# A change to a kernel

A Trainium2 kernel in raw Bass. Each change is traced through the code before it is run; then its result is given, and at the end why.

## The inputs

From the reference program:

~~~python
D_MODEL = 1024
BATCH = 1
SEQ = 256
DEPTH = 2
MEM_TOKENS = 256
GRID_W = 64
A_HEADS = 4
A_HEAD_DIM = D_MODEL // 8
A_WIDTH = A_HEADS * A_HEAD_DIM
A_CONV = 5
A_CHUNK = 128
B_HEADS = 8
B_HEAD_DIM = D_MODEL // 16
B_WIDTH = B_HEADS * B_HEAD_DIM
NA_ROWS = 8
NA_COLS = 16
C_HEADS = 8
C_HEAD_DIM = D_MODEL // 16
C_WIDTH = C_HEADS * 2 * C_HEAD_DIM
Q_BLOCK = 128
X_HEADS = 4
X_HEAD_DIM = D_MODEL // X_HEADS
FFN_HIDDEN = -(-8 * D_MODEL // (3 * 256)) * 256
ROPE_THETA = 10000.0
LN_EPS = 1e-5
DEEPNORM_ALPHA = (2 * DEPTH) ** 0.25
DEEPNORM_BETA = (8 * DEPTH) ** -0.25
N_EVEN = (DEPTH + 1) // 2
N_ODD = DEPTH // 2
EVEN_IN = 4 * A_WIDTH + 4 * A_HEADS + 3 * B_WIDTH
STATE_NEG = -1e30
CTX_LEN = 256
HEAD_DIM = 64
GROUP_W = D_MODEL // 4
N_HEADS = GROUP_W // HEAD_DIM
N_KV_HEADS = N_HEADS // 2
GQ = N_HEADS // N_KV_HEADS
KV_W = N_KV_HEADS * HEAD_DIM
IN_W = 5 * GROUP_W + 2 * (GROUP_W + 2 * KV_W)
SHORT_CONV = 3
CONF_CONV = 31
WINDOW = 128
N_EXPERTS = 16
EPS = 1e-6
def setup_inputs(seed=0):
    out = dict(first_inputs(seed))
    for name, value in second_inputs(seed + 1).items():
        if name != "x":
            out[name + "_2"] = value
    return out
def setup_inputs(seed=0):
    import zlib
    import numpy as np
    out = dict(_drawn_inputs(seed))
    spreads = {}
    factors = {'even_rpb': 8.0,
     'odd_lambda': 7.376,
     'odd_subln_g': 7.491,
     'ada_b_2': 3.68,
     'norm1_g_2': 8.0,
     'norm2_g_2': 45.183,
     'conv_b_b_2': 64.0,
     'conv_ln_g_2': 200.0,
     'conv_ln_b_2': 200.0,
     'sink_2': 8.0,
     'q_norm_g_2': 189.024,
     'k_norm_g_2': 64.0,
     'final_g_2': 200.0,
     'conv_b_w_2': 3.478}
    for name, (base, spread) in spreads.items():
        noise = np.random.default_rng([zlib.crc32(name.encode()), seed]).standard_normal(out[name].shape)
        drawn = base * np.exp(spread * noise) if base else spread * noise
        out[name] = __import__('jax').numpy.asarray(drawn.astype(out[name].dtype))
    for name, factor in factors.items():
        out[name] = (out[name] * factor).astype(out[name].dtype)
    return out
~~~

## The kernel

This version passes the check below. Parts that the changes do not touch are left out, as marked.

~~~python
import math
from contextlib import ExitStack
import numpy as np
import concourse.bass as bass
from concourse import mybir
F32 = mybir.dt.float32
F32R = mybir.dt.float32r
ALU = mybir.AluOpType
ACT = mybir.ActivationFunctionType
AX = mybir.AxisListType
P = 128
D = 1024
# ... lines 13 to 21 left out
C_HEADS = 8
# ... lines 23 to 38 left out
UK, UN = 4, 512
RING = 12
MEM_HI, X_HI, HI_AT, HI_SLOTS, RAW_AT, RAW_SLOTS = 0, 1, 2, 4, 6, 6
# ... lines 42 to 56 left out
EVENTS = ("const_in", "ident_in", "cols_in", "gate_b_in", "gate_w_in", "sink_in", "x_in", "mem_in", "ctx_in", "nab_in", "ln_row_in", "final_row_in", "xT", "proj",
          "var", "rstd", "x_ready", "x2", "conv", "silu", "gate_abs", "gate_exp", "gate_ln1", "gate_ln",
          "gate_rows", "gate_cols", "decay", "decay_exp", "nmax", "probs", "probs_exp",
          "probsT", "oT", "rope_out", "sq", "rms", "hid", "lam_in", "lam_sums", "lam_exps", "zero", "ssq", "sc_silu",
          "mods_rows", "mods", "diag", "gates_bc", "u_in", "uconv", "u_norm", "yb", "xhat", "hT", "aff_exp", "w_hi", "w_lo", "xT_hi", "y_hi", "y_lo", "h_full", "h_hi", "gate_w_hi",
          "aff", "top", "out_dma", "ab_in", "logit_max", "router_in", "gbc_free", "u_in2", "uvar", "ssq2", "short", "ssq_act")
def weight_plan(w):
    units = []
    def block(key, mat, n0, n1, kc=KC):
        m = mat.rearrange("(c p) n -> p c n", p=P)
        for h in range(0, kc, UK):
            units.append((key + (h // UK,), m[:, h:min(h + UK, kc), n0:n1]))
    def matrix(key, mat, kc=KC):
# ... lines 70 to 75 stand in the diff
    matrix(("even_out",), w["even_w_out"][0])
    for layer in range(DEPTH):
        if layer == 1:
            matrix(("odd_in",), w["odd_w_in"][0])
# ... lines 80 to 95 stand in the diff
            block(("in2", layer, b), w["w_in_2"][layer], n0, n1)
        matrix(("out2", layer), w["w_out_2"][layer])
        units.append((("experts", layer), None))
    return units
def experts_per_group(layer):
    return 2 if layer == 0 else 4
def moe_units(layer):
    g = experts_per_group(layer)
# ... lines 104 to 113 left out
    def mark(self, kind, key, n=1):
        self.count[kind] = self.count.get(kind, 0) + n
        assert (kind, key) not in self.seen, (kind, key)
# ... lines 117 to 119 left out
def build(nc, w, out, table, stop=None):
    marks = Marks(table)
    units = weight_plan(w)
    first2 = [key[0] for key, _ in units].index("in2")
    split_units = [u for u in range(first2) if units[u][0][0] != "ada"]
    place = {u: i for i, u in enumerate(split_units)}
    unit_at, n = {}, 0
    for key, _ in units:
        unit_at[key] = n
        n += 1 if key[0] != "experts" else len(moe_units(key[1])) * (NE // experts_per_group(key[1]))
    with ExitStack() as ctx:
# ... lines 131 to 138 left out
        ring, ring_r = both("ring", [P, RING, UK, UN])
# ... lines 140 to 200 left out
        dvar = area(6144, C_HEADS, SEQ)
# ... lines 202 to 219 left out
        mods_rows = [con("mlmask")[:, 256:768], con("sel4")]
# ... lines 221 to 245 left out
        raw_in = [sem(f"raw_in{i}") for i in range(RAW_SLOTS)]
# ... lines 247 to 250 left out
        def signal(kind, key, n=1):
            marks.mark(kind, key, n)
            return S[kind], n
        def after(kind, key):
            return S[kind], marks.value(kind, key)
        def slot_of(u):
            if u < first2:
                return RAW_AT + u % RAW_SLOTS, raw_in[u % RAW_SLOTS], 16 * (u // RAW_SLOTS + 1)
            v = u - first2
            return v % RING, ring_in[v % RING], 16 * (v // RING + 1)
        def hi_of(u):
            return ring_r[:, HI_AT + place[u] % HI_SLOTS]
# ... lines 263 to 266 left out
        def full(key):
            b, n = fills[key]
            return bank_full[b], n
        def freed(key):
            return bank_free[fills[key][0]], 1
        def bank_of(key):
            return bank[fills[key][0]]
# ... lines 274 to 292 left out
        def block2_units(layer):
            us = []
            for s in range(2 if layer == 0 else 1):
                for kind in range(2):
                    for h in range(N_HEADS):
                        kv = h // 2
                        tok = [0, SEQ] if s == 0 else [SEQ]
                        us.append(unit(f"mix{layer}", len(us), [half(qk, 4 * kind + h // 2, h % 2, SEQ * s)],
# ... lines 301 to 305 left out
            return us
# ... lines 307 to 312 left out
        def mem_units(layer):
            return [unit(f"mem{layer}", h, [qT[:, 2 * h, :], qT[:, 2 * h + 1, :]],
                         [[kT[:, 2 * h, :], kT[:, 2 * h + 1, :]]], X_HD ** -0.5,
                         [v_rows[:, kb, X_HD * h:X_HD * h + X_HD] for kb in range(2)],
                         [(y1T[:, 2 * h, :], 0), (y1T[:, 2 * h + 1, :], 0)], parts=[(x_hi[:, c], y1_lo[:, c]) for c in (2 * h, 2 * h + 1)]) for h in range(X_HEADS)]
        @block.tensor
        def _(pe):
            def open_bank(key, b):
                fills[key] = (b, filled[b] + 1)
                if filled[b]:
                    pe.wait_ge(bank_free[b], filled[b])
                filled[b] += 1
                return bank[b]
            dense = [0]
            def dense_bank(key):
                dense[0] += 1
                return open_bank(key, dense[0] % 4)
            def weights(key):
                slot, loaded, n = slot_of(unit_at[key])
                pe.wait_ge(loaded, n)
                return ring[:, slot]
            def w_block(key, kc=KC):
                halves = [weights(key + (h,)) for h in range(-(-kc // UK))]
                return lambda c: halves[c // UK][:, c % UK]
# ... lines 337 to 340 left out
            def read(key, n):
                for h in range(n):
                    last_reader[unit_at[key + (h,)]] = last_fill[0]
            def split_weights(key, h):
                u = unit_at[key + (h,)]
# ... lines 346 to 352 left out
            def half_through(key, h, mm):
                halves_read[0] += 1
                last_reader[unit_at[key + (h,)]] = (half_read, halves_read[0])
                mm.then_inc(half_read, 1)
            def project_T(key, src, width=512):
                out_banks = [dense_bank(key + ("out", j)) for j in range(width // 256)]
                last_out[key] = key + ("out", len(out_banks) - 1)
                for h in range(2):
                    hi, lo = split_weights(key, h)
                    for j, b in enumerate(out_banks):
                        for m in range(2):
                            c0 = (2 * j + m) * P
                            for c in range(UK):
                                mm = passes(b[:, SEQ * m:SEQ * m + SEQ], (hi[:, c, c0:c0 + P], lo[:, c, c0:c0 + P]), src(UK * h + c),
                                            h == m == c == 0, h == m == 1 and c == UK - 1)
# ... lines 368 to 371 left out
                last_reader[unit_at[key + (1,)]] = last_fill[0]
            def project_rows(key, src, kc=KC):
                out_banks = [dense_bank(key + ("out", t)) for t in range(T2)]
                last_out[key] = key + ("out", T2 - 1)
                for h in range(-(-kc // UK)):
                    hi, lo = split_weights(key, h)
                    for t, b in enumerate(out_banks):
                        for c in range(UK * h, min(UK * h + UK, kc)):
                            mm = passes(b[:, :], tuple(v[:, t * P:t * P + P] for v in src(c)), (hi[:, c - UK * h], lo[:, c - UK * h]),
# ... lines 381 to 385 left out
                last_reader[unit_at[key + (h,)]] = last_fill[0]
            def project_rows2(key, src, tiles):
                wb = w_block(key)
                for t in tiles:
                    b = dense_bank(key + ("out", t))
# ... lines 391 to 394 left out
            def to_T(key, rows, tiles):
                for t in tiles:
                    for h in range(2):
                        b = dense_bank(key + (t, h))
# ... lines 399 to 407 left out
            def scores(u):
                parts = 1 if u["keys"] == 256 else 2
                for part in range(parts):
                    b = open_bank(("s",) + u["key"] + (part,), 4 + u["n"] % 2 if parts == 1 else (4, 2)[u["n"] % 2] + part)
# ... lines 412 to 419 left out
            def turn(u):
                pe.wait_ge(*after("probs", u["key"]))
                pr = probs_of(u)
                for part in range(u["keys"] // 256):
                    key = ("pT",) + u["key"] + (part,)
                    b = open_bank(key, 6)
# ... lines 426 to 430 left out
            def values(u):
                pe.wait_ge(*after("probsT", u["key"]))
                b = open_bank(("o",) + u["key"], 7)
# ... lines 434 to 440 left out
            def attend(us, score=scores):
                for u in us[:2]:
                    score(u)
                for i in range(len(us) + 1):
                    if i < len(us):
                        turn(us[i])
                    if i + 2 < len(us):
                        score(us[i + 2])
                    if i:
                        values(us[i - 1])
# ... lines 451 to 460 left out
            for kind in range(2):
                g = dense_bank(("gates", kind))
# ... lines 463 to 471 left out
            g = open_bank(("gate_cols",), 7)
# ... lines 473 to 481 left out
            for h in range(A_HEADS):
                if h == 0:
                    pe.wait_ge(*after("const_in", 0))
                b = open_bank(("cb", h), 6)
# ... lines 486 to 491 left out
                b = open_bank(("s", "ml", h, 0), 4 + h % 2)
# ... lines 493 to 501 left out
            attend(na_units)
            pe.wait_ge(*after("oT", ("na", B_HEADS - 1)))
            def out_proj(key, kc=KC, src=y_parts):
                for nb in range(2):
                    project_rows(key + (nb,), src, kc)
            def norm_T(i):
                for t in range(T2):
                    pe.wait_ge(*after("x_ready", (i, t)))
# ... lines 510 to 516 stand in the diff
                        mm = pe.matmul(b[32 * j:32 * j + 32, :], scT[:, UK * h + k, :], ws[j][:, k],
                                       start=(h == 0 and k == 0), stop=(h == 1 and k == UK - 1))
                if h == 0:
                    half_through(("ada", l, g, 0), 3, mm)
                else:
                    mm.then_inc(*filled_now(key))
                for j in range(4):
                    last_reader[unit_at[key + (h, j)]] = last_fill[0] if h else (half_read, halves_read[0])
            def ada_T(l, g):
                pe.wait_ge(*after("mods_rows", (l, g)))
                b = dense_bank(("modsT", l, g))
                for q in range(4):
                    mm = pe.transpose(b[:, P * q:P * q + P], mods_rows[g % 2][:, P * q:P * q + P], ident)
                mm.then_inc(*filled_now(("modsT", l, g)))
            out_proj(("even_out",))
            for layer in range(DEPTH):
                if layer == 1:
                    pe.wait_ge(*after("xT", (2, T2 - 1, 1)))
                    for b in range(4):
                        project_T(("odd_in", b), x_parts)
                        for j in range(2):
                            for m in range(2):
                                c = 4 * b + 2 * j + m
                                pe.wait_ge(*after("proj", ("raw", c)))
                                r = open_bank(("rot", c), 4 + c % 2)
# ... lines 542 to 547 left out
                    def diff_scores(u):
                        for m in range(2):
                            h = u["n"]
                            b = open_bank(("s",) + u["key"] + (m,), (4, 2)[h % 2] + m)
# ... lines 552 to 555 left out
                    def square_sums(u):
                        pe.wait_ge(*after("ssq", u["n"]))
                        b = open_bank(("ss", u["n"]), u["n"] % 2)
# ... lines 559 to 574 left out
                if layer == 0:
                    pe.wait_ge(*after("xT", ("mem", T2 - 1, 1)))
                for b in range(2):
                    project_T(("mem_kv", layer, b), m_parts)
                for b in range(2, 4):
                    project_rows(("mem_kv", layer, b), m_parts)
                norm_T(n0)
# ... lines 582 to 589 stand in the diff
                pe.wait_ge(*after("xT", (n0 + 1, T2 - 1, 1)))
                for b in range(-(-FFN // UN)):
# ... lines 592 to 602 stand in the diff
                if layer == 0:
                    norm_T(n0 + 2)
            if stop:
                return
            for layer in range(DEPTH):
                seqs = 2 if layer == 0 else 1
                n_tok = SEQ * seqs
                tiles = range(2 * seqs)
                def gate_rows_of(kind):
                    for s in range(seqs):
                        pe.wait_ge(*after("diag", (layer, kind, s)))
                        for h in range(2):
                            b = dense_bank(("gbc", layer, kind, s, h))
                            pe.matmul(b[:, :], con("ones"), diag[:, 4 * h:4 * h + 4, :].rearrange("p a b -> p (a b)"),
                                      start=True, stop=True).then_inc(*filled_now(("gbc", layer, kind, s, h)))
                def hidden_T(kind, ts, use=None):
                    for t in ts:
                        pe.wait_ge(*after("xhat", (layer, kind, t)))
                    for c in range(KC):
                        b = dense_bank(("h", layer, kind, c))
# ... lines 623 to 634 left out
                def chunk(name, wb, at):
                    b = dense_bank(("c", layer, name))
# ... lines 637 to 639 left out
                def keys(name, wb, at):
                    for kv in range(2):
                        b = dense_bank(("c", layer, f"{name}{kv}"))
# ... lines 643 to 647 left out
                def values2(name, wb, at):
                    b = dense_bank(("c", layer, name))
# ... lines 650 to 654 left out
                def square_sums2(names):
                    for name in names:
# ... lines 657 to 659 left out
                        b = open_bank(("qss", layer, name), 4 + i)
                        pe.matmul(b[:, 0:n], con("blk64"), sq[:, i, 0:n], start=True, stop=True).then_inc(*filled_now(("qss", layer, name)))
                def rotations(names):
                    for name in names:
                        pe.wait_ge(*(after("proj", ("qk", layer, name)) if name[0] == "c" else after("rms", ("qk", layer, name))))
                        b = open_bank(("rot2", layer, name), 6 + int(name[2]))
# ... lines 666 to 688 left out
                for tp in range(seqs):
                    b = dense_bank(("u", layer, tp))
# ... lines 691 to 696 left out
                for c in range(2):
                    b = dense_bank(("ub", layer, c))
# ... lines 699 to 703 left out
                us = block2_units(layer)
                attend(us)
                pe.wait_ge(*after("oT", us[-1]["key"]))
# ... lines 707 to 710 left out
                logits = open_bank(("logits", layer), 6)
# ... lines 712 to 720 left out
                b = dense_bank(("affT", layer))
# ... lines 722 to 725 left out
                b = dense_bank(("posT", layer))
# ... lines 727 to 731 left out
                u0, U = unit_at[("experts", layer)] - first2, len(order)
# ... lines 733 to 736 left out
                with pe.Fori(0, NE // G) as i:
# ... lines 738 to 750 left out
                    def product(bi, dst, src):
                        for h in range(2):
# ... lines 753 to 755 left out
                            for c in range(UK):
                                for j in range(G):
                                    k = (2 * bi + h) * G + j
                                    mm = pe.matmul(dst[W * j:W * j + W, :], src[:, UK * h + c, W * j:W * j + W],
                                                   ring[:, (u0 + k) % RING, c, :], start=(h == 0 and c == 0),
                                                   stop=(h == 1 and c == UK - 1))
# ... lines 762 to 786 left out
        def _(sp):
            sp.dma_start(const[:, 0:P], w["consts"][:, 0:P]).then_inc(*signal("ident_in", 0, 16))
            sp.dma_start(x[:, 0:2, :], w["x"][0].rearrange("(t p) d -> p t d", p=P)).then_inc(*signal("x_in", 0, 16))
            def slot_before(u):
                if u < first2:
                    return u - RAW_SLOTS if u >= RAW_SLOTS else None
# ... lines 793 to 795 left out
                if slot >= RAW_AT:
                    return max(b for b in range(first2) if RAW_AT + b % RAW_SLOTS == slot)
                if slot >= HI_AT:
                    return max(b for b in split_units if HI_AT + place[b] % HI_SLOTS == slot)
                return unit_at[("mem_kv", DEPTH - 1, 3, 1)] if slot == MEM_HI else unit_at[("up", DEPTH - 1, FFN // UN, 1)]
            u, moe_last = 0, {}
            for key, view in units:
# ... lines 803 to 806 left out
                if key[0] == "experts":
# ... lines 808 to 810 left out
                    def load(k, expert):
                        name, nb, h, j = order[k % U]
                        view = w[name][layer, expert(j + (G if k >= U else 0))].rearrange("(c p) n -> p c n", p=P)
                        sp.dma_start(ring[:, (v + k) % RING], view[:, UK * h:UK * h + UK, UN * nb:UN * nb + UN])\
# ... lines 815 to 848 left out
        def _(pool):
# ... lines 850 to 854 left out
            def norm_rows_in(i):
                if i == 0:
                    pool.wait_ge(*after("oT", ("na", B_HEADS - 1)))
                else:
                    for t in range(T2):
                        pool.wait_ge(*after("x_ready", (i - 1, t)))
                for k, name in enumerate(("ln_g", "ln_b")):
# ... lines 862 to 868 stand in the diff
                kc, n = units[u][1].shape[1:]
                whole, lo = (r[:, slot_of(u)[0], 0:kc, 0:n] for r in (ring, ring_r))
                pool.wait_ge(*after("w_hi", u))
                pool.tensor_tensor(lo, whole, hi_of(u)[:, 0:kc, 0:n], ALU.subtract).then_inc(*signal("w_lo", u))
                if i == HI_SLOTS:
                    for r in range(ROWS):
                        pool.dma_start(nab[64 * (r % 2):64 * (r % 2) + 64, r // 2, :, :].rearrange("p h (i k) -> p h i k", k=GRID_W),
# ... lines 876 to 890 left out
        def _(act):
            steps = [0]
            def link(ins):
                steps[0] += 1
                ins.then_inc(act_step, 1)
                act.wait_ge(act_step, steps[0])
            def copy_T(key, dst, func=ACT.Copy):
                act.wait_ge(*full(key))
# ... lines 899 to 907 stand in the diff
                    slot, loaded, count = slot_of(u)
                    if i >= HI_SLOTS:
                        act.wait_ge(*last_reader[split_units[i - HI_SLOTS]])
                    act.wait_ge(loaded, count)
                    act.activation(hi_of(u)[:, 0:kc, 0:n_col], ring[:, slot, 0:kc, 0:n_col], ACT.Copy).then_inc(*signal("w_hi", u))
                    split[0] += 1
            def follow(block_key, last=True, limit=len(split_units)):
                h = 0
                while block_key + (h,) in unit_at:
                    more = block_key + (h + 1,) in unit_at
                    if more or last:
                        split_through(min(limit, place[unit_at[block_key + (h,)]] + HI_SLOTS))
                    h += 1
            def evac(key, dst, func=ACT.Copy, a=None):
                block_key = key[:-2]
                projected = key[-2:-1] == ("out",) and unit_at[block_key + (0,)] in place
                if projected:
                    follow(block_key, last=False)
                act.wait_ge(*full(key))
                src = bank_of(key)[:, 0:int(np.prod(dst.shape[1:]))]
                if len(dst.shape) == 3:
                    src = src.rearrange("p (a b) -> p a b", a=dst.shape[1])
                link(act.activation(dst, src, func))
                act.sem_inc(*freed(key))
                if projected and key == last_out[block_key]:
                    follow(block_key)
            def done(kind, key):
                act.sem_inc(*signal(kind, key))
            def to_T(key, event, dst, t):
                for h in range(2):
                    act.wait_ge(*full(key + (h,)))
                    act.activation(dst[:, 4 * h:4 * h + 4, t * P:t * P + P], bank_of(key + (h,))[:, :].rearrange("p (a b) -> p a b", a=4),
                                   ACT.Copy).then_inc(*signal("xT_hi", event + (h,)))
            def roots(i, *blocks):
                for block_key in blocks:
                    follow(block_key, limit=place[max(u for u in split_units if units[u][0][:-1] == blocks[-1])])
# ... lines 944 to 946 left out
                if i == 0:
                    act.wait_ge(*after("zero", "scT"))
                    act.activation(scT[:, :, 0:2], col("cc", 0, 16).rearrange("p (c s) -> p c s", s=2), ACT.Silu)\
                       .then_inc(*signal("sc_silu", 0))
                follow(blocks[-1])
# ... lines 952 to 955 left out
            def exps(u, scale_in=True):
# ... lines 957 to 961 left out
                for t in range(2):
                    if u["bias"] is None:
                        key = ("s",) + u["key"] + (0 if parts == 1 else t,)
                        act.wait_ge(*full(key))
                        src = bank_of(key)[:, 0:512] if parts == 2 else bank_of(key)[:, 256 * t:256 * t + 256]
# ... lines 967 to 974 left out
                    for t in range(2):
                        link(act.activation(small[:, m, 4 + t:5 + t], u["sink"], ACT.Exp, bias=small[:, m, t:t + 1]))
                done("probs_exp", u["key"])
            def evac_T(u):
                if u["n"] >= 2:
                    act.wait_ge(*full(("o", u["key"][0], u["n"] - 2)))
                for part in range(u["keys"] // 256):
# ... lines 982 to 993 stand in the diff
            for t in range(T2):
                to_T(("xT", "in", t), ("in", t), x_hi, t)
            split_through(HI_SLOTS - 1)
            for b in (0, 1):
                for j in range(2):
                    c = 4 * b + 2 * j
                    evac(("even_in", b, "out", j), qk_pad[:, c:c + 2, 2:2 + SEQ])
# ... lines 1001 to 1008 left out
            for t in range(T2):
                evac(("even_in", 2, "out", t), a_v[:, t, :])
            for j in range(2):
                evac(("even_in", 3, "out", j), a_oT[:, 2 * j:2 * j + 2, :], ACT.Sigmoid)
            done("proj", "a_o")
            act.wait_ge(*full(("gate_cols",)))
            g = bank_of(("gate_cols",))
# ... lines 1016 to 1022 left out
            for b in (4, 5):
                for j in range(2):
                    c = 4 * (b - 4) + 2 * j
                    evac(("even_in", b, "out", j), b_qkT[:, c:c + 2, :])
            for t in range(T2):
                evac(("even_in", 6, "out", t), b_v[:, t, :])
# ... lines 1029 to 1039 left out
            attend(na_units)
            for layer in range(DEPTH):
                if layer == 1:
# ... lines 1043 to 1045 left out
                    for b in range(4):
                        for j in range(2):
                            for m in range(2):
                                c = 4 * b + 2 * j + m
                                if m == 0:
                                    follow(("odd_in", b), last=False)
# ... lines 1052 to 1056 left out
                                link(act.activation(raw[:, c % 2, :], bank_of(("odd_in", b, "out", j))[:, 256 * m:256 * m + 256], ACT.Copy))
                                done("proj", ("raw", c))
                            act.sem_inc(*freed(("odd_in", b, "out", j)))
                        follow(("odd_in", b))
                    for b in (4, 5):
                        for t in range(T2):
                            evac(("odd_in", b, "out", t), v_rows[:, t, 512 * (b - 4):512 * (b - 4) + 512])
                            done("proj", ("odd_in", b, "out", t))
                    def diff_exps(u):
                        act.wait_ge(*after("nmax", u["key"]))
                        for m in range(2):
                            for t in range(2):
                                key = ("s",) + u["key"] + (m,)
                                link(act.activation(diff_probs(u, m)[:, t, :], bank_of(key)[:, 256 * t:256 * t + 256], ACT.Exp,
# ... lines 1071 to 1074 left out
                    def diff_out(u):
                        key = ("o",) + u["key"]
                        act.wait_ge(*full(key))
                        act.activation(u["y"][0][0], bank_of(key)[:, 0:SEQ], ACT.Copy)
                        if u["n"] >= 2:
                            act.wait_ge(*full(("ss", u["n"] - 2)))
                        link(act.activation(raw[:, u["n"] % 2, :], bank_of(key)[:, 0:SEQ], ACT.Square))
# ... lines 1082 to 1091 left out
                    act.activation(dvar, dvar, ACT.Sqrt).then_inc(*signal("rstd", "diff"))
# ... lines 1093 to 1095 left out
                n0 = 3 * layer
                name = ("even_out", "odd_out")[layer]
                roots(n0, (name, 0), (name, 1))
                for b in range(2):
                    for j in range(2):
                        c = 4 * b + 2 * j
                        evac(("mem_kv", layer, b, "out", j), kT[:, c:c + 2, :])
                for b in range(2, 4):
# ... lines 1104 to 1115 stand in the diff
                    b, j = k // 2, k % 2
                    key = ("gate", layer, b, "out", j)
                    follow(("gate", layer, b), last=False)
                    act.wait_ge(*full(key))
                    if k >= 2:
                        act.wait_ge(*after("h_full", (layer, k - 2)))
                    link(act.activation(hsilu[:, k % 2, :], bank_of(key)[:, :], ACT.Silu))
                    act.sem_inc(*freed(key))
                    done("silu", (layer, k))
                    if key == last_out[key[:-2]]:
                        follow(("gate", layer, b))
                        follow(("up", layer, b))
                        for i in range(2 * b, k + 1):
                            act.wait_ge(*after("h_full", (layer, i)))
# ... lines 1130 to 1142 stand in the diff
                return
            def squares_of(layer, kind, ts):
                mine = scalar_tiles(layer, kind, ts)
                if (layer, kind) == (0, 0):
                    act.wait_ge(*after("ctx_in", 0))
                    act.wait_ge(*after("x_ready", (5, T2 - 1)))
                for t in mine:
# ... lines 1150 to 1155 left out
            for layer in range(DEPTH):
# ... lines 1157 to 1159 left out
                def gate_rows_of(kind):
                    for s in range(seqs):
                        for h in range(2):
# ... lines 1163 to 1165 left out
                            evac(("gbc", layer, kind, s, h), g_row[:, s, 512 * h:512 * h + 512])
# ... lines 1167 to 1171 left out
                def hidden_T(kind, ns):
                    for c in range(KC):
                        act.wait_ge(*full(("h", layer, kind, c)))
                        for s in range(ns):
                            ins = act.activation(xT[:, c, SEQ * s:SEQ * s + SEQ], bank_of(("h", layer, kind, c))[:, SEQ * s:SEQ * s + SEQ],
# ... lines 1177 to 1184 left out
                for i in range(2):
                    evac(("c", layer, f"bv{i}"), sig[:, i, 0:n_tok])
                    done("u_in", (layer, "v", i))
                for i in range(2):
# ... lines 1189 to 1191 left out
                    link(act.activation(sq[:, i, 0:n_tok], bank_of(key)[:, 0:n_tok], ACT.Sigmoid))
                    act.sem_inc(*freed(key))
                    done("u_in", (layer, "g", i))
                def qk_evac(name):
                    n = n_tok if name[1] == "q" else 2 * SEQ
                    evac(("c", layer, name), qk[:, QK_AT[name], 0:n])
# ... lines 1198 to 1210 left out
                evac(("c", layer, "dv"), v2[:, :, 1, :])
# ... lines 1212 to 1218 left out
                evac(("c", layer, "cv"), v2[:, :, 0, :])
                done("proj", ("v2", layer, "cv"))
                roots(("dk0", "dk1"))
                for j, name in enumerate(("ab0", "ab1", "ac0", "ac1")):
                    evac(("c", layer, name), y_lo[:, j, 0:n_tok])
# ... lines 1224 to 1227 left out
                for c in range(2):
# ... lines 1229 to 1231 left out
                    link(act.activation(y_lo[:, 2 + c, 0:n_tok], bank_of(key)[:, 0:n_tok], ACT.Silu, bias=col("cln_b", at), scale=col("cln_g", at)))
                    act.sem_inc(*freed(key))
                    done("yb", (layer, c))
                attend(block2_units(layer))
# ... lines 1236 to 1260 left out
        def _(dve):
            steps = [0]
            def link(ins):
                steps[0] += 1
                ins.then_inc(dve_step, 1)
                dve.wait_ge(dve_step, steps[0])
            def done(kind, key):
                dve.sem_inc(*signal(kind, key))
            def drop(key):
                dve.sem_inc(*freed(key))
            def ada_T(l, g):
                key = ("modsT", l, g)
                dve.wait_ge(*full(key))
                src = bank_of(key)[:, :].rearrange("p (q j r) -> p j q r", q=4, j=4)[:, :, :, 0:2]
                at = COLS["ada_b"][0] + 48 * l + 16 * g
                bias = cols[:, at:at + 16].rearrange("p (j q) -> p j q", j=4).unsqueeze(3).to_broadcast([P, 4, 4, 2])
                dst = mods_all[:, l, 16 * g:16 * g + 16, :].rearrange("p (j q) s -> p j q s", j=4)
                link(dve.tensor_tensor(dst, src, bias, ALU.add))
                drop(key)
            def residual_norm(i, key):
                for nb in range(2):
                    for t in range(T2):
# ... lines 1283 to 1285 left out
                        link(dve.scalar_tensor_tensor(xs, xs, ALPHA, bank_of(k)[:, :], ALU.mult, ALU.add))
# ... lines 1287 to 1291 left out
                for t in range(T2):
                    dve.wait_ge(*after("rstd", (i, t)))
                    link(dve.reciprocal(rstd[:, t:t + 1], std[:, t:t + 1]))
# ... lines 1295 to 1298 left out
            def rest_T(key, event, hi, lo, t):
                for h in range(2):
                    dve.wait_ge(*after("xT_hi", event + (h,)))
                    src = bank_of(key + (h,))[:, :].rearrange("p (a b) -> p a b", a=4)
# ... lines 1303 to 1309 left out
            def maxima(u):
# ... lines 1311 to 1314 left out
                for part in range(parts):
# ... lines 1316 to 1318 left out
                    src = bank_of(key)[:, :].rearrange("p (t k) -> p t k", k=u["keys"])
# ... lines 1320 to 1335 left out
            def normalise(u):
# ... lines 1337 to 1340 left out
                link(dve.reciprocal(small[:, m, 8:10], small[:, m, 2:4]))
# ... lines 1342 to 1344 left out
            def output(u, gate=None):
                key = ("o",) + u["key"]
                dve.wait_ge(*full(key))
                for i, (y, p0) in enumerate(u["y"]):
                    src = bank_of(key)[p0:p0 + y.shape[0], 256 * i:256 * i + 256]
# ... lines 1350 to 1361 left out
            def attend(us):
                for u in us[:2]:
                    maxima(u)
                for i in range(len(us) + 2):
                    if i < len(us):
                        normalise(us[i])
                    if i >= 2:
                        output(us[i - 2])
                    if i + 2 < len(us):
                        maxima(us[i + 2])
            def gates():
                dve.wait_ge(*after("gate_b_in", 0))
                dve.wait_ge(*after("xT", ("mem", T2 - 1, 1)))
                for kind, dst in ((0, g_in), (1, g_forget)):
                    dve.wait_ge(*full(("gates", kind)))
                    src = bank_of(("gates", kind))[0:4, :].rearrange("p (d k) -> p d k", d=2)
# ... lines 1378 to 1421 left out
            def decays(h):
# ... lines 1423 to 1425 left out
                for d in range(2):
                    cb = bank_of(("cb", h))[:, 256 * d:256 * d + 256].unsqueeze(1).to_broadcast([P, 2, SEQ])
# ... lines 1428 to 1431 left out
            def mixes(h):
# ... lines 1433 to 1436 left out
                for d in range(2):
                    for t in range(2):
                        e = decay[h % 2][:, d, t, :]
                        ins = dve.scalar_tensor_tensor(e, bank_of(key)[:, 256 * t:256 * t + 256], P ** -0.5, e, ALU.mult, ALU.mult,
# ... lines 1441 to 1449 left out
                link(dve.reciprocal(small[:, m, 8:12], big))
# ... lines 1451 to 1471 left out
            attend(na_units)
            dve.memset(scT, 0.0).then_inc(*signal("zero", "scT"))
            residual_norm(0, ("even_out",))
            for layer in range(DEPTH):
                n0 = 3 * layer
                if layer == 1:
# ... lines 1478 to 1488 left out
                    for c in range(16):
# ... lines 1490 to 1493 left out
                        link(dve.tensor_tensor(dst, bank_of(("rot", c))[:, 0:SEQ], con("sin1"), ALU.mult))
                        drop(("rot", c))
                        dve.tensor_tensor(dst, dst, rcos[:, c % 2, :], ALU.add).then_inc(*signal("rope_out", c))
                    def diff_maxima(u):
                        m = u["n"] % 2
                        for k in range(2):
                            key = ("s",) + u["key"] + (k,)
                            dve.wait_ge(*full(key))
                            link(dve.tensor_reduce(small[:, m, 12 + 2 * k:14 + 2 * k],
                                                   bank_of(key)[:, :].rearrange("p (t k) -> p t k", t=2), AX.X, ALU.max))
                        link(dve.tensor_scalar(small[:, m, 0:4], small[:, m, 12:16], -u["scale"], None, ALU.mult))
                        done("nmax", u["key"])
                    def diff_normalise(u):
                        m = u["n"] % 2
                        dve.wait_ge(*after("probs_exp", u["key"]))
                        link(dve.reciprocal(small[:, m, 8:12], small[:, m, 4:8]))
# ... lines 1510 to 1516 left out
                        ins.then_inc(*signal("probs", u["key"]))
                    for u in diff_units[:2]:
                        diff_maxima(u)
                    for i in range(C_HEADS + 2):
                        if i < C_HEADS:
                            diff_normalise(diff_units[i])
                        if i >= 2:
# ... lines 1524 to 1533 stand in the diff
                        y = y1T[:, h, :]
                        dve.scalar_tensor_tensor(y, y, lam[:, 6:7], dvar[:, h, :], ALU.mult, ALU.mult)\
                           .then_inc(*signal("oT", ("diff", h)))
                    for h in range(C_HEADS):
                        dve.wait_ge(*after("y_hi", ("diff", h)))
                        dve.tensor_tensor(y1_lo[:, h], y1T[:, h, :], x_hi[:, h], ALU.subtract).then_inc(*signal("y_lo", ("diff", h)))
                    residual_norm(n0, ("odd_out",))
                norm_T(n0)
                attend(mem_units(layer))
                residual_norm(n0 + 1, ("mem_o", layer))
                norm_T(n0 + 1)
                for k in range(FC // 2):
                    key = ("up", layer, k // 2, "out", k % 2)
                    dve.wait_ge(*after("silu", (layer, k)))
                    dve.wait_ge(*full(key))
                    link(dve.tensor_tensor(hT[:, 2 * k:2 * k + 2, :].rearrange("p a b -> p (a b)"), bank_of(key)[:, :], hsilu[:, k % 2, :], ALU.mult))
                    drop(key)
                    done("h_full", (layer, k))
                    if key == last_out[key[:-2]]:
                        for i in range(k // 2 * 2, k + 1):
                            dve.wait_ge(*after("h_hi", (layer, i)))
# ... lines 1555 to 1562 stand in the diff
                    norm_T(n0 + 2)
            if stop:
                return
            def gate_diag(layer, kind, seqs):
                for s in range(seqs):
                    if s:
                        dve.wait_ge(*full(("gbc", layer, kind, 0, 1)))
                    g = mods_all[:, layer, 16 + 24 * kind:24 + 24 * kind, s:s + 1].to_broadcast([P, KC, P])
                    dve.tensor_tensor(diag, ident.unsqueeze(1).to_broadcast([P, KC, P]), g, ALU.mult)\
                       .then_inc(*signal("diag", (layer, kind, s)))
            def norm_rows(layer, kind, ts):
# ... lines 1574 to 1582 left out
                link(dve.reciprocal(rstd[:, 0:len(ts)], std[:, 0:len(ts)]))
# ... lines 1584 to 1591 left out
            for layer in range(DEPTH):
# ... lines 1593 to 1623 left out
                for names in (("dq0", "dq1"), ("dk0", "dk1")):
                    for i, name in enumerate(names):
# ... lines 1626 to 1628 left out
                        link(dve.tensor_scalar(qvar[:, i, 0:n], bank_of(key)[:, 0:n], 1.0 / HD, EPS, ALU.mult, ALU.add))
                        drop(key)
                        done("ssq", ("qk", layer, name))
                    for i, name in enumerate(names):
                        n = n_tok if name[1] == "q" else 2 * SEQ
                        dve.wait_ge(*after("rstd", ("qk", layer, name)))
                        link(dve.reciprocal(qvar[:, i, 0:n], qvar[:, i, 0:n]))
# ... lines 1636 to 1638 left out
                for name in ("dq0", "dq1", "dk0", "dk1", "cq0", "cq1", "ck0", "ck1"):
# ... lines 1640 to 1642 left out
                    dve.tensor_tensor(rtmp[:, 0, :], bank_of(key)[:, 0:SEQ], con("sin2"), ALU.mult)
# ... lines 1644 to 1647 left out
                for i in range(2):
# ... lines 1649 to 1651 left out
                    seq = [v.rearrange("p (s k) -> p s k", k=SEQ) for v in (y_lo[:, 2 + i, 0:n_tok], bank_of(key)[:, 0:n_tok])]
# ... lines 1653 to 1661 left out
                for tp in range(seqs):
                    key = ("u", layer, tp)
                    dve.wait_ge(*full(key))
                    for t in range(2):
                        link(dve.bn_stats(stats[:, 2 * tp + t, 0, :], bank_of(key)[:, 256 * t:256 * t + 256]))
# ... lines 1667 to 1669 left out
                link(dve.reciprocal(rstd[:, 0:len(tiles)], std[:, 0:len(tiles)]))
                for tp in range(seqs):
                    key = ("u", layer, tp)
                    for t in range(2):
                        tt = 2 * tp + t
                        ins = dve.tensor_scalar(u_rows[:, tt, :], bank_of(key)[:, 256 * t:256 * t + 256], mv[:, tt, 0:1], rstd[:, tt:tt + 1],
# ... lines 1676 to 1679 left out
                attend(block2_units(layer))
                dve.wait_ge(*after("gates_bc", (layer, 0)))
                n = 0
                for nb in range(2):
                    for t in tiles:
                        key = ("out2", layer, nb, "out", t)
                        dve.wait_ge(*full(key))
                        link(dve.tensor_tensor(btmp[:, n % 2, :], bank_of(key)[:, :], g_row[:, t // 2, 512 * nb:512 * nb + 512], ALU.mult))
# ... lines 1688 to 1699 left out
                lg = bank_of(key)[:, 0:NE * L].rearrange("p (s t e) -> p s t e", s=seqs, t=T2)
# ... lines 1701 to 1707 left out
                link(dve.reciprocal(total, peak))
# ... lines 1709 to 1714 left out
                link(dve.tensor_copy(left[0:R, :], bank_of(key)[0:R, 0:SEQ]))
# ... lines 1716 to 1725 left out
                link(dve.tensor_copy(posT[:, :, :, :].rearrange("p t s e -> p t (s e)")[:, :, 0:R],
                                     bank_of(key)[:, 0:P].rearrange("p (t r) -> p t r", t=T2)[:, :, 0:R]))
# ... lines 1728 to 1817 left out
WEIGHTS = ("x", "mem", "even_w_in", "even_w_out", "odd_w_in", "odd_lambda", "odd_w_out", "mem_wq", "mem_wkv", "mem_wo",
           "ffn_w_gu", "ffn_w_down", "ln_g", "ln_b", "ctx_2", "ada_w_2", "w_in_2", "sink_2", "w_out_2", "router_w_2",
# ... lines 1820 to 1855 left out
~~~

## The check

Each version is built for the chip and then run in the instruction-level simulator with its race detector on. The run must end, and the outputs must be finite and agree with the reference within bounds. A version can fail by a data race, a semaphore race, a deadlock, NaN or inf, wrong values, a read of memory that it has not written, or a refusal by the build. The simulator fills memory that was never written with NaN and refuses most reads of bytes that still belong to an earlier tile.

## Change 1, to the kernel above

~~~diff
--- before.py
+++ after.py
@@ -70,6 +70,11 @@
         n = mat.shape[1]
         for b in range(0, n, UN):
             block(key + (b // UN,), mat, b, min(b + UN, n), kc)
+    def ada_half(layer, g, h):
+        ada = w["ada_w_2"][layer].rearrange("(c p) n -> p c n", p=P)
+        for j in range(4):
+            c = 4 * g + j
+            units.append((("ada", layer, g, h, j), ada[:, UK * h:UK * h + UK, UN * c:UN * c + UN]))
     e = w["even_w_in"][0]
     for b, n0 in enumerate((0, 512, 1024, 1536, 2064, 2576, 3088)):
         block(("even_in", b), e, n0, n0 + 512)
@@ -80,16 +85,15 @@
             matrix(("odd_out",), w["odd_w_out"][0])
         matrix(("mem_kv", layer), w["mem_wkv"][layer])
         matrix(("mem_q", layer), w["mem_wq"][layer])
+        for h in range(2):
+            ada_half(layer, 0, h)
         matrix(("mem_o", layer), w["mem_wo"][layer])
         for b in range(0, FFN, UN):
             n = min(UN, FFN - b)
             block(("gate", layer, b // UN), w["ffn_w_gu"][layer], b, b + n)
             block(("up", layer, b // UN), w["ffn_w_gu"][layer], FFN + b, FFN + b + n)
-            g, h = b // UN // 2, b // UN % 2
-            ada = w["ada_w_2"][layer].rearrange("(c p) n -> p c n", p=P)
-            for j in range(4):
-                c = 4 * g + j
-                units.append((("ada", layer, g, h, j), ada[:, UK * h:UK * h + UK, UN * c:UN * c + UN]))
+            if b // UN < 4:
+                ada_half(layer, 1 + b // UN // 2, b // UN % 2)
         matrix(("down", layer), w["ffn_w_down"][layer], FC)
     for layer in range(DEPTH):
         for b, n0, n1 in IN2_BLOCKS:
@@ -510,7 +514,10 @@
                     to_T(("xT", i), lambda t: x[:, t, :], [t])
             def ada_rows(l, g, h):
                 key = ("ada", l, g)
-                b = open_bank(key, 6 + g % 2) if h == 0 else bank_of(key)
+                if h == 1:
+                    b = bank_of(key)
+                else:
+                    b = open_bank(key, 5 + g) if g else dense_bank(key)
                 ws = [weights(key + (h, j)) for j in range(4)]
                 for k in range(UK):
                     for j in range(4):
@@ -582,8 +589,12 @@
                 pe.wait_ge(*after("xT", (n0, T2 - 1, 1)))
                 for b in range(2):
                     project_T(("mem_q", layer, b), x_parts)
+                if layer == 0:
+                    pe.wait_ge(*after("sc_silu", 0))
+                ada_rows(layer, 0, 0)
                 pe.wait_ge(*after("proj", ("mem_q", layer, 1, "out", 1)))
                 attend(mem_units(layer))
+                ada_rows(layer, 0, 1)
                 pe.wait_ge(*after("oT", (f"mem{layer}", X_HEADS - 1)))
                 out_proj(("mem_o", layer))
                 norm_T(n0 + 1)
@@ -592,11 +603,10 @@
                     width = min(UN, FFN - b * UN)
                     project_T(("gate", layer, b), x_parts, width)
                     project_T(("up", layer, b), x_parts, width)
-                    if b == 0 and layer == 0:
-                        pe.wait_ge(*after("sc_silu", 0))
-                    ada_rows(layer, b // 2, b % 2)
-                    if b in (2, 4):
-                        ada_T(layer, b // 2 - 1)
+                    if b < 4:
+                        ada_rows(layer, 1 + b // 2, b % 2)
+                    if b in (0, 2):
+                        ada_T(layer, b // 2)
                 pe.wait_ge(*after("hid", (layer, FC // 2 - 1)))
                 ada_T(layer, 2)
                 out_proj(("down", layer), FC, hid_T)
@@ -862,7 +872,7 @@
                     pool.dma_start(ln_row[:, k, :], w[name][i // 3, i % 3].partition_broadcast(P))\
                         .then_inc(*signal("ln_row_in", (i, k), 16))
             def place_of(*key):
-                return place[unit_at[key]] + HI_SLOTS
+                return place[unit_at[key]] + HI_SLOTS - 1
             at = {place_of("even_out", 0, 0): 0, place_of("mem_q", 0, 0, 0): 1, place_of("gate", 0, 0, 0): 2,
                   place_of("odd_in", 0, 0): 3, place_of("mem_q", 1, 0, 0): 4, place_of("gate", 1, 0, 0): 5}
             for i, u in enumerate(split_units):
@@ -899,9 +909,9 @@
                 n = dst.shape[1]
                 act.activation(dst, bank_of(key)[:, :].rearrange("p (a b) -> p a b", a=n), func)\
                    .then_inc(*freed(key))
-            split = [0]
+            split, hold = [0], [len(split_units)]
             def split_through(n):
-                while split[0] < min(n + 1, len(split_units)):
+                while split[0] < min(n + 1, hold[0]):
                     i = split[0]
                     u = split_units[i]
                     kc, n_col = units[u][1].shape[1:]
@@ -982,12 +992,14 @@
                     key = ("pT",) + u["key"] + (part,)
                     evac(key, probsT_of(u)[:, 2 * part:2 * part + 2, :])
                 done("probsT", u["key"])
-            def attend(us):
+            def attend(us, between=None):
                 for i in range(len(us) + 1):
                     if i < len(us):
                         exps(us[i])
                     if i:
                         evac_T(us[i - 1])
+                    if between and i == 2:
+                        between()
             act.dma_start(cols[:, :], w["cols"]).then_inc(*signal("cols_in", 0, 16))
             act.dma_start(gate_b[:, :], w["gate_b"]).then_inc(*signal("gate_b_in", 0, 16))
             split_through(0)
@@ -1104,12 +1116,22 @@
                     for t in range(T2):
                         evac(("mem_kv", layer, b, "out", t), v_rows[:, t, 512 * (b - 2):512 * (b - 2) + 512])
                 norm_T(n0)
+                hold[0] = place[unit_at[("mem_o", layer, 0, 0)]]
                 for b in range(2):
                     for j in range(2):
                         c = 4 * b + 2 * j
                         evac(("mem_q", layer, b, "out", j), qT[:, c:c + 2, :])
                         done("proj", ("mem_q", layer, b, "out", j))
-                attend(mem_units(layer))
+                def two_units():
+                    hold[0] += RAW_SLOTS - 4
+                    split_through(hold[0])
+                attend(mem_units(layer), two_units)
+                hold[0] = len(split_units)
+                if layer:
+                    act.wait_ge(*full(("modsT", 0, 2)))
+                follow(("mem_q", layer, 1))
+                evac(("ada", layer, 0), mods_rows[0])
+                done("mods_rows", (layer, 0))
                 roots(n0 + 1, ("mem_o", layer, 0), ("mem_o", layer, 1))
                 norm_T(n0 + 1)
                 for k in range(FC // 2):
@@ -1130,13 +1152,14 @@
                             c = 2 * i
                             hi = hT_hi[0][:, c:c + 2] if c < 16 else hT_hi[1][:, c - 16:c - 14]
                             act.activation(hi, hT[:, c:c + 2, :], ACT.Copy).then_inc(*signal("h_hi", (layer, i)))
-                        if b % 2:
-                            if b == 5:
+                        if b in (1, 3):
+                            g = 1 + b // 2
+                            if g == 2:
                                 act.wait_ge(*full(("modsT", layer, 0)))
                             elif layer:
-                                act.wait_ge(*full(("modsT", 0, b // 2)))
-                            evac(("ada", layer, b // 2), mods_rows[b // 2 % 2])
-                            done("mods_rows", (layer, b // 2))
+                                act.wait_ge(*full(("modsT", 0, 1)))
+                            evac(("ada", layer, g), mods_rows[g % 2])
+                            done("mods_rows", (layer, g))
                 roots(n0 + 2, ("down", layer, 0), ("down", layer, 1))
                 norm_T(n0 + 2)
             if stop:
@@ -1524,10 +1547,9 @@
                             dve.wait_ge(*full(("ss", i - 2)))
                             link(dve.tensor_scalar(dvar[:, i - 2, :], bank_of(("ss", i - 2))[:, 0:SEQ], 1.0 / P, LN_EPS, ALU.mult, ALU.add))
                             drop(("ss", i - 2))
+                            link(dve.reciprocal(dvar[:, i - 2, :], dvar[:, i - 2, :]))
                         if i + 2 < C_HEADS:
                             diff_maxima(diff_units[i + 2])
-                        if i >= 2:
-                            link(dve.reciprocal(dvar[:, i - 2, :], dvar[:, i - 2, :]))
                     done("rms", "diff")
                     dve.wait_ge(*after("rstd", "diff"))
                     for h in range(C_HEADS):
@@ -1555,8 +1577,8 @@
                             hi = hT_hi[0][:, 2 * i:2 * i + 2] if i < 8 else hT_hi[1][:, 2 * i - 16:2 * i - 14]
                             dve.tensor_tensor(hT_lo[:, 2 * i:2 * i + 2], hT[:, 2 * i:2 * i + 2, :], hi, ALU.subtract)\
                                .then_inc(*signal("hid", (layer, i)))
-                        if k // 2 in (2, 4):
-                            ada_T(layer, k // 4 - 1)
+                        if k // 2 in (0, 2):
+                            ada_T(layer, k // 4)
                 ada_T(layer, 2)
                 residual_norm(n0 + 2, ("down", layer))
                 if layer == 0:
~~~

### Trace

**Step 1. Hunks in order.**
- `weight_plan`: ada group 0 (two halves, 8 units) moves between `mem_q` and `mem_o`. Groups 1 and 2 sit behind `up` for b = 0..3. Raw slots 6..11.
- PE `ada_rows`: group 0 takes a dense bank (0..3), group 1 bank 6, group 2 bank 7.
- PE layer loop: `ada_rows(layer,0,0)` before the memory attention, `(layer,0,1)` after it. In the FFN, rows for b<4 and `ada_T` at b = 0, 2.
- Pool `place_of`: the norm-row load comes one split unit earlier.
- ACT: `hold` caps `split_through`; `attend` takes a `between` call.
- ACT memory part: cap, two splits inside attend, then evacuation of `("ada",layer,0)` to `mods_rows[0]`.
- ACT FFN: evacuations of groups 1, 2 at b = 1, 3.
- DVE: the `dvar` reciprocal moves ahead of `diff_maxima`; `ada_T` at k//2 = 0, 2.

**Step 2. Unit list.** Per layer there are 2 halves up front plus b = 0..3, six halves, 24 units, as before (b = 0..5). The call `ada_half(layer, 1 + b//2, b%2)` gives (1,0),(1,1),(2,0),(2,1), and PE uses `1 + b // 2, b % 2`. The names match. `down` still ends the raw units, so the choice of `slot_before` at the in2 border keeps its candidates. Lines 815 to 848, where SP waits, are left out.

**Step 3. Raw slots around the memory part.** Number `mem_q` u0..u0+3, ada h0 u0+4..7, ada h1 u0+8..11, `mem_o` u0+12..15. A unit replaces the one six before it. Can `ada_rows(layer,0,0)` get its weights? They replace u0-2, u0-1 (`mem_kv` block 3), u0 and u0+1, all read earlier by PE. Half 1 replaces u0+2, u0+3, u0+4, u0+5, read by `mem_q` and by half 0, whose `last_reader` is `(half_read, halves_read[0])`. The weight loads of both halves need no `mem_o` split.

**Step 4. ACT running ahead.** Does ACT block on a `mem_o` load that needs ada half 1 while PE needs ACT for attention? After `mem_kv` block 3, `follow` reaches place + 4, which is `mem_q(1,1)`, exactly the last before the cap. Then `hold[0] = place[mem_o 0 0]` and `min(n + 1, hold[0])` stop there. In attend at i = 2, `hold[0] += 2` and `split_through` takes u0+12 and u0+13. These replace u0+6 and u0+7, read by half 0, which PE issued before attend. The hi slots belong to `mem_q(0,0)` and `(0,1)`, already read. The next two, u0+14 and u0+15, replace u0+8 and u0+9, read by half 1; they are reached by `follow(("mem_q", layer, 1))` only after ACT's attend is issued in full. From ACT, PE's `values` of the last unit needs only `probsT`, already signalled. No cycle.

**Step 5. The dense bank held across attention.** `mem_units` has 256 keys, so scores use banks 4 and 5, `turn` bank 6, `values` bank 7. No dense bank is opened between the halves. The four column strips each start with `start=(h == 0 and k == 0)` in their own quadrant. The Trainium skill's PSUM page says first_mm clears the bank only on the quadrants written, so the strips do not disturb each other, and half 1 accumulates on intact bits. Opening waits for the evacuation of `mem_q` block 0 out 0, which ACT performs. `mem_o` opens four dense banks; the fourth is this one, freed by `evac(("ada", layer, 0), ...)`, ahead of `roots(n0 + 1`. That evac needs only half 1. In `evac`, `key[-2:-1]` is `(layer,)`, not `("out",)`, so no wrong lookup.

**Step 6. scT.** Is `scT` ready before the first use? The layer-0 `pe.wait_ge(*after("sc_silu", 0))` moved along with it. ACT signals it in `roots(0, ...)`, before the `mem_kv` evacuations; DVE's memset precedes `residual_norm(0`. It is met without a cycle.

**Step 7. mods_rows.** Writers and readers of buffer 0: (0,0) is transposed at b = 0; (0,2) waits `full(("modsT", layer, 0))`; (1,0) waits `full(("modsT", 0, 2))`; (1,2) waits modsT(1,0). Buffer 1: (0,1), then (1,1) behind `full(("modsT", 0, 1))`. The `mods_rows` marks rise in order 0, 1, 2 on ACT alone. The first write of `mods_rows[0]` over its `mlmask` columns comes after the `x_ready` of norm 0, past the mLSTM decays.

**Step 8. FFN dense banks.** Relative rotation: gate0 0,1; up0 2,3; modsT(0) 0; gate1 1,2; up1 3,0; gate2 1,2; up2 3,0; modsT(1) 1; gate3 2,3; up3 0,1. up1 needs bank 0 from DVE `ada_T` at k = 1 (k//4 = 0), which needs `h_hi` for 0 and 1 and the PE transposes, all behind block 0. At k = 5, k//4 = 1 matches PE's `ada_T(layer, 1)` at b = 2, whose `mods_rows` comes from ACT at the end of b = 1. ACT's early split of gate(2,0) needs up(1,0) read, and PE gets there with banks 3 and 0 as above. Bank 6 opens at b = 0 after ACT freed pT; bank 7 at b = 2 after DVE freed the outputs. Last trip: b = 4, 5 have no ada; gate(5,0) replaces a unit of ada (2,1), already read. modsT(2) takes bank 0; `down`'s fourth bank is that one, dropped by DVE before `residual_norm(n0 + 2`.

**Step 9. Pool.** With +3, Pool waits for `oT` of the last neighbourhood unit after `w_lo` of `even_out(1,1)`, for x_ready(0) after `mem_q(1,1)`, for x_ready(1) after `up(0,1)`, for x_ready(2) after `odd_in(1,1)`. Each held unit is needed only after the awaited event. Layer 1 is alike. The body issuing x_ready is left out.

**Step 10. DVE reciprocal.** It follows the linked `tensor_scalar` writing the same `dvar` slice and is linked itself; all eight slices are done before `done("rms", "diff")`. The values are unchanged.

**Step 11. Weighing.** No fault was found. The riskiest new access is the group-0 bank kept open over attention together with the split-ahead of `mem_o`. The cap `while split[0] < min(n + 1, hold[0])` closes the deadlock, and the bank list 4..7 of the attention closes the conflict. The remaining risk lies in the lines left out. The forecast is a pass.

Verdict before the run: it passes the check (chance of passing: 86 in 100).

### Result

The version passed the check.

## Why change 1 passed

A near version deadlocked:

~~~text
DeadlockException: Deadlock detected!
simulate(): machine quiescent with 17 timeline(s) still parked — deadlock:
  core 0 I-10283: parked on SemWait { wait: SyncWait { sync_type: semaphore, id: 238, ant_name: Some("raw_in2"), wait_mode: sem_ge_imm, wait_value: Some(112), wait_reg: None }, receive_overhead_ns: 8 }
  core 0 I-12995: parked on SemWait { wait: SyncWait { sync_type: semaphore, id: 212, ant_name: Some("bank_full4"), wait_mode: sem_ge_imm, wait_value: Some(7), wait_reg: None }, receive_overhead_ns: 7 }
[cut]
~~~

From that version to this one:

~~~diff
--- before.py
+++ after.py
@@ -993,5 +993,5 @@
                     evac(key, probsT_of(u)[:, 2 * part:2 * part + 2, :])
                 done("probsT", u["key"])
-            def attend(us):
+            def attend(us, between=None):
                 for i in range(len(us) + 1):
                     if i < len(us):
@@ -999,4 +999,6 @@
                     if i:
                         evac_T(us[i - 1])
+                    if between and i == 2:
+                        between()
             act.dma_start(cols[:, :], w["cols"]).then_inc(*signal("cols_in", 0, 16))
             act.dma_start(gate_b[:, :], w["gate_b"]).then_inc(*signal("gate_b_in", 0, 16))
@@ -1115,5 +1117,5 @@
                         evac(("mem_kv", layer, b, "out", t), v_rows[:, t, 512 * (b - 2):512 * (b - 2) + 512])
                 norm_T(n0)
-                hold[0] = place[unit_at[("mem_o", layer, 0, 0)]] + RAW_SLOTS - 4
+                hold[0] = place[unit_at[("mem_o", layer, 0, 0)]]
                 for b in range(2):
                     for j in range(2):
@@ -1121,5 +1123,8 @@
                         evac(("mem_q", layer, b, "out", j), qT[:, c:c + 2, :])
                         done("proj", ("mem_q", layer, b, "out", j))
-                attend(mem_units(layer))
+                def two_units():
+                    hold[0] += RAW_SLOTS - 4
+                    split_through(hold[0])
+                attend(mem_units(layer), two_units)
                 hold[0] = len(split_units)
                 if layer:
~~~

The easiest place to break is ACT running ahead into the `mem_o` splits. The deciding line is `hold[0] = place[unit_at[("mem_o", layer, 0, 0)]]`.

The near version set that value plus `RAW_SLOTS - 4`, that is 2 higher. The first `evac` of `mem_q` then called `follow(block_key, last=False)`. This reached place + 4, the first `mem_o` unit, before `act.wait_ge(*full(key))`.

In layer 0, `mem_q` is units 26 to 29, ada group 0 is 30 to 37, and `mem_o` starts at 38. Unit 38 uses slot 38 % 6 = 2 and count 16 * (38 // 6 + 1) = 112. That is exactly the parked `raw_in2` wait.

Its load replaces unit 32, which PE reads in `ada_rows(layer, 0, 0)`. That call makes the fifth dense opening since `mem_q` began, over four dense banks, so it needs the bank of `mem_q` block 0 out 0, which only the blocked evacuation frees. So ACT waits for the load, the load for PE, and PE for ACT. The `bank_full4` wait of 7 is likely DVE at the first memory unit's scores, which PE never reached.

Now the two splits come from `between()` inside the attention. PE has half 0 in its queue before that attention. The rule comes from the code's slot reuse and bank counts. The message confirms the wait on the `mem_o` load; its printed part does not show the waits of PE and SP.

On a chip. No chip run of this version is shown, and a pass in the simulator leaves that open.

The trace in hindsight. The forecast was right. Step 4 decided it, with step 5's note that the bank opening waits for the evacuation of `mem_q` block 0 out 0.

Step 11 is imprecise where it says the cap `while split[0] < min(n + 1, hold[0])` "closes the deadlock". The near version keeps that line and deadlocks, so the line is not enough without the value that step 4 names. What closes it is the cap's value: the place of `mem_o` (0, 0) instead of 2 more, with the two splits moved into the attention.

Recounted and correct: the slot replacements of steps 3 and 4, the FFN bank rotation in step 8, and the Pool places in step 9.

Steps 2, 7 and 9 touched left-out lines: SP's load waits, the decays, and the body that issues x_ready. The pass settles those doubts for the simulator only.

To carry over. When weights are moved into a shared slot ring, and an engine splits units ahead before it frees a PSUM bank, compute which unit each early split replaces. Then check that the replaced unit's reader needs no bank which that same engine still has to free.
